# A change to a kernel

A Trainium2 kernel in raw Bass. Each change is traced through the code before it is run; then its result is given, and at the end why.

## The inputs

From the reference program:

~~~python
D_MODEL = 1024
BATCH = 1
SEQ = 256
DEPTH = 2
D_FF = 2816
N_NORMS = 6
EPS = 1e-6
HEAD_DIM = 64
CONV_CH = 512
CONV_K = 31
SWA_HQ = 8
SWA_HKV = 2
SWA_G = SWA_HQ // SWA_HKV
WINDOW = 128
BLK = 128
FOX_H = 16
AB_IN = 2 * CONV_CH + SWA_HQ * HEAD_DIM + 2 * SWA_HKV * HEAD_DIM
AB_OUT = CONV_CH + SWA_HQ * HEAD_DIM
FOX_IN = 3 * FOX_H * HEAD_DIM + FOX_H
FOX_OUT = FOX_H * HEAD_DIM
NEG = -1e30
CHUNK = 64
N_A_LAYERS = DEPTH // 2
N_B_LAYERS = DEPTH - N_A_LAYERS
A_HEADS = 8
A_DQK = D_MODEL // 16
A_DV = D_MODEL // 8
A_QK = A_HEADS * A_DQK
A_V = A_HEADS * A_DV
A_IN = 2 * A_QK + 2 * A_V + 2 * A_HEADS
B_HEADS = 16
B_DH = D_MODEL // B_HEADS
B_DIM = B_HEADS * B_DH
LEFT_CHUNKS = 8
BAND = (LEFT_CHUNKS + 1) * CHUNK
MAX_REL = 256
N_REL = 2 * MAX_REL + 1
D_FF_2 = -(-8 * D_MODEL // (3 * 256)) * 256
NEG_INIT = -1e30
_drawn_inputs = setup_inputs
def setup_inputs(seed=0):
    out = dict(first_inputs(seed))
    for name, value in second_inputs(seed + 1).items():
        if name != "x":
            out[name + "_2"] = value
    return out
def setup_inputs(seed=0):
    import zlib
    import numpy as np
    out = dict(_drawn_inputs(seed))
    spreads = {}
    factors = {'a_g_head_2': 4.106, 'b_rel_bias_2': 8.0, 'kv_norm_g_2': 5.711}
    for name, (base, spread) in spreads.items():
        noise = np.random.default_rng([zlib.crc32(name.encode()), seed]).standard_normal(out[name].shape)
        drawn = base * np.exp(spread * noise) if base else spread * noise
        out[name] = __import__('jax').numpy.asarray(drawn.astype(out[name].dtype))
    for name, factor in factors.items():
        out[name] = (out[name] * factor).astype(out[name].dtype)
    return out
~~~

## The kernel

This version passes the check below. Parts that the changes do not touch are left out, as marked.

~~~python
import itertools
from contextlib import ExitStack
import concourse.bass as bass
from concourse import mybir
F32 = mybir.dt.float32
F32R = mybir.dt.float32r
BF16 = mybir.dt.bfloat16
ALU = mybir.AluOpType
ACT = mybir.ActivationFunctionType
AX_X = mybir.AxisListType.X
P = 128
S = 256
T = S // P
D = 1024
KB = D // P
# ... lines 16 to 19 left out
RING = 3
CH = 512
CB = CH // P
TAPS = 31
# ... lines 24 to 44 left out
O_BLOCK = {SWA: 4, FOX: 0, REL: 0}
# ... lines 46 to 50 left out
PHASES = 4
TURNS = 8
PE_CB = 3
# ... lines 54 to 129 left out
        at = steps.index(s) + 1
# ... lines 131 to 148 left out
def program(nc, A, out):
# ... lines 150 to 154 left out
    with ExitStack() as ctx:
        def sb(name, shape, dt=F32):
            return ctx.enter_context(nc.sbuf_tensor(name, shape, dt))
        def sem(name):
            return ctx.enter_context(nc.semaphore(name))
# ... lines 160 to 166 left out
        xt_hi, xt_lo = xt[:, :, 0:S], xt[:, :, S:2 * S]
# ... lines 168 to 170 left out
        rstd = sb("rstd", [P, T])
# ... lines 172 to 183 left out
        r_row = sb("r_row", [P, S])
        ident = sb("ident", [P, P])
# ... lines 186 to 199 left out
        kt = sb("kt", [P, 8, S])
        dist = kt[:, 0:2, :].rearrange("p a b -> p (a b)")[:, 0:3 * P]
# ... lines 202 to 206 left out
        a_pad = sb("a_pad", [P, TAPS - 1 + S])
        xn_blocks = xn[:, :, :].rearrange("p t n -> p (t n)").rearrange("p (b n) -> p b n", n=S)
        a_late = xn_blocks[:, 0:PE_CB, :]
        acc_odd = xn_blocks[:, 3, :]
        acc = xn_blocks[:, 4:8, :]
        a_phases = mx[:, :, :].rearrange("p a b -> p (a b)")[:, 0:PE_CB * 4 * (TAPS - 1 + S)]\
# ... lines 213 to 218 stand in the diff
        o_gate = mx[:, 0:8, :].rearrange("p a b -> p (a b)").rearrange("p (t n) -> p t n", t=T)
        og_gain = kt[:, 4:8, :].rearrange("p a b -> p (a b)")
        zw = sb("zw", [P, KB, 32])
        by_32 = sb("by_32", [P, 32])
# ... lines 223 to 249 left out
        ps = ctx.enter_context(nc.psum_tensor("ps", [P, 8, 512], F32))
# ... lines 251 to 262 left out
        piece_used = sem("piece_used")
# ... lines 264 to 314 left out
        by_32_made = sem("by_32_made")
        lf_step = sem("lf_step")
        conv_turned = sem("conv_turned")
        a_made = sem("a_made")
        a_turned = sem("a_turned")
# ... lines 320 to 325 stand in the diff
        phases_padded = sem("phases_padded")
        conv_spread = sem("conv_spread")
        conv_summed = sem("conv_summed")
        conv_made = sem("conv_made")
        mean_made = sem("mean_made")
        centered = sem("centered")
        squared = sem("squared")
        var_made = sem("var_made")
        conv_rstd = sem("conv_rstd")
        conv_normed = sem("conv_normed")
# ... lines 336 to 389 left out
        def chunks_before(s):
            return sum(1 for x in steps[:steps.index(s)] if x["kind"] == "proj")
        def out_half(s, n):
            return (n // 2) ^ (s["mixer"] == SWA)
        def evacuated(n):
            chunks = [x["scaled"] for x in steps if x["kind"] == "proj"][:n]
            of = chunks[-1]
            return (proj_scaled if of else proj_read), sum(1 for c in chunks if c == of)
        r_by = lambda n: r_row[:, :].unsqueeze(1).to_broadcast([P, n, S])
# ... lines 399 to 404 stand in the diff
                return 6
            return 4 * (s["slot"] % 2)
        Z_BANK, SUMS_BANK = 2, 7
        def bank_reader(s):
            n = [x["chunk"] for x in steps if x["kind"] == "proj" and x["n"] and x["slot"] == s["slot"] - 1]
# ... lines 410 to 499 left out
        def _(pool):
# ... lines 501 to 515 left out
            const(nc.gpsimd.memset(ident[:, :], 0.0))
            select(ident[:, :], [[-1, P]], 0, 1, 1.0)
# ... lines 518 to 532 left out
            def weigh(m):
                piece = [s["piece"] for s in steps if s["kind"] == "mix" and s["mixer"] == m][0] + 1
                raw_piece, hi_piece, lo_piece = (v[piece % RING] for v in (raw, w_hi, w_lo))
                for u in range(PAIRS[m]):
                    h, pr = 2 * (PAIR0[m] + u), prob[u % 3]
                    pool.wait_ge(rmass_made, RMASS0[m] + u + 1)
                    for q in range(T):
                        cols = slice(P * q, P * q + P * (q + 1))
# ... lines 541 to 544 left out
                    if 2 <= u < 6:
                        part = slice(512 * (u - 2), 512 * (u - 1))
# ... lines 547 to 560 left out
            for cols, base in ((slice(0, P), 0), (slice(P, 3 * P), P)):
# ... lines 562 to 577 left out
            pool.dma_start(conv_rows[0:TAPS, :], A["conv_w"][0]).then_inc(small_landed, 16)
            for n, name in enumerate(("conv_b", "conv_ln_g", "conv_ln_b")):
                pool.dma_start(conv_rows[TAPS + n:TAPS + n + 1, :], A[name]).then_inc(small_landed, 16)
            pool.dma_start(sinks[:, :], spread(A["swa_sinks"][0])).then_inc(small_landed, 16)
            pool.wait_ge(consts_made, N_CONST)
            late = A["conv_w"][0][:, (CB - PE_CB) * P:CH]
            for n in range(PHASES):
                turns = len(range(n, TAPS, PHASES))
                by_group = conv_phases[0:turns, :].rearrange("q (g s c) -> q g s c", s=PHASES, c=32)
                pool.dma_start(by_group[:, :, n, :], late[n:TAPS:PHASES, :].rearrange("q (g c) -> q g c", c=32))\
                    .then_inc(small_landed, 16)
            gate_columns(FOX)
            for u, s in enumerate(gained):
                if u + 2 < len(gained):
# ... lines 592 to 606 left out
                    if s is last_gain[FOX]:
                        weigh(FOX)
                    if s is last_gain[REL]:
                        weigh(REL)
                    if s["kind"] == "pre" and s["to_swa"]:
# ... lines 612 to 623 stand in the diff
            def link(ins):
                nonlocal n_step
                n_step += 1
                ins.then_inc(act_step, 1)
            def linked():
                if n_step:
                    act.wait_ge(act_step, n_step)
            def hi(p, more=0, more_landed=0):
                slot = p % RING
                act.wait_ge(raw_landed[slot], landed(p) + more_landed)
                if p >= RING or not isinstance(more, int):
                    act.wait_ge(piece_used, p - RING + 1 + more)
                nc.scalar.copy(w_hi[slot][:, :], raw[slot][:, :]).then_inc(hi_made, 1)
            hi_upto, hi_skip = next_splits(hi)
            def border_hi(p, part):
                slot, cols = p % RING, slice(part * PIECE // 2, (part + 1) * PIECE // 2)
                act.wait_ge(raw_landed[slot], landed(p))
                act.wait_ge(piece_used, p - RING + 1)
                nc.scalar.copy(w_hi[slot][:, cols], raw[slot][:, cols]).then_inc(hi_made if part else border_hi_half, 1)
            def first_hi(k):
                part = slice(512 * k, 512 * (k + 1))
                act.wait_ge(first_landed[k], 32)
                nc.scalar.copy(w_hi[0][:, part], raw[0][:, part]).then_inc(first_hi_made if k < 3 else hi_made, 1)
            def root(src, ln, dst, eps_tile, made):
# ... lines 648 to 650 left out
                nc.scalar.activation(dst, ln, ACT.Exp, scale=-0.5).then_inc(made, 1)
            def post_square(s, t):
# ... lines 653 to 656 left out
                else:
                    act.wait_ge(piece_used, s["piece"])
# ... lines 659 to 666 left out
            def pre_square(s, t):
# ... lines 668 to 675 left out
                root(ssq[:, t:t + 1], lnv[:, t:t + 1], rstd[:, t:t + 1], epst[:, 0:1], rstd_made)
            def turn(s, *groups):
                for g in groups:
                    t, half, bank = group_place(s, g)
                    if s["kind"] == "again":
                        act.wait_ge(piece_used, s["piece"] - 1 + half)
                    act.wait_ge(turned, 4 * s["turn"] + g + 1)
                    nc.scalar.copy(xt_hi[:, 4 * half:4 * half + 4, t * P:(t + 1) * P],
# ... lines 684 to 715 left out
            def ffn(s):
                f, p = s["index"], s["piece"]
                def hidden_hi(src, dst):
                    nc.scalar.copy(dst[:, :, :], src).then_inc(ht_hi_made, 1)
                def chunk_(c, odd, more=0, more_landed=0, pieces=True, copy=False):
                    if copy:
                        act.wait_ge(piece_used, p + 4 + more)
                        nc.scalar.copy(gu_part, ps[:, GU_LOOP:GU_LOOP + 4, S:2 * S]).then_inc(gu_copied, 1)
# ... lines 724 to 732 left out
                for t, used in enumerate(((gu_tile0, f + 1), (piece_used, p + 2))):
                    act.wait_ge(*used)
                    act.wait_ge(rstd_made, T * s["stat"] + t + 1)
                    nc.scalar.activation(sg[:, t, :], ps[:, GU_BANKS[0][t], 0:FC], ACT.Silu,
                                         scale=rstd[:, t:t + 1]).then_inc(silu_made, 1)
# ... lines 738 to 740 left out
                nc.scalar.copy(r_row[:, :], ps[:, R_BANK, 0:S]).then_inc(r_row_made, 1)
# ... lines 742 to 744 left out
                chunk_(1, 1, copy=True)
                with act.Fori(2, NC - 1, 2) as c:
                    chunk_(c, 0, 3 * (c - 1), 32 * (c - 1), copy=True)
                    chunk_(c + 1, 1, 3 * c, 32 * c, copy=True)
                for k in range(2):
# ... lines 750 to 753 left out
                    nc.scalar.copy(ht_hi[0][:, k, :], hid[:, k, :]).then_inc(ht_hi_made if k else ht_hi_first_half, 1)
# ... lines 755 to 759 left out
            def proj(s):
                m, form, what, b0 = s["mixer"], s["form"], s["what"], half_of(s) if s["n"] else None
# ... lines 762 to 784 left out
                if s.get("spread"):
                    act.wait_ge(r_row_turned, s["r"] + 1)
                    nc.scalar.copy(r_row[:, :], ps[:, b0 + 2, 0:S]).then_inc(r_row_made, 1)
# ... lines 788 to 797 left out
                if s["n"]:
                    act.wait_ge(piece_used, last + 1)
                if s.get("first") and s.get("defer"):
                    act.wait_ge(rstd_made, T * (s["stat"] + 1))
                if form == "token":
                    at = 512 * int(what[1])
                    for t in range(T):
                        if what[0] == "v":
                            done = nc.scalar.mul(vt[:, t, at:at + 512], ps[:, b0 + t, :], rstd[:, t:t + 1])
                        else:
                            done = nc.scalar.activation(o_gate[:, t, at:at + 512], ps[:, b0 + t, :], ACT.Sigmoid,
                                                        scale=rstd[:, t:t + 1])
                elif form == "gates":
                    act.wait_ge(gates_made, GATES[m] + 1)
                    linked()
                    nc.scalar.copy(z_rows, ps[:, Z_BANK, 0:S]).then_inc(z_rows_made, 1)
                    hi_upto(last + RING)
                    act.wait_ge(gates_made, GATES[m] + 2)
                    for t in range(T):
                        done = nc.scalar.mul(z[:, t, :], ps[:, Z_BANK + 1, 16 * t:16 * t + 16], rstd[:, t:t + 1])
                elif form == "sums":
                    act.wait_ge(gates_made, GATES[m] + 3)
                    done = nc.scalar.copy(c_rows[:, :], ps[:, SUMS_BANK, 0:S])
# ... lines 821 to 831 left out
            def proj_swa(s):
                what, b0, last = s["what"], half_of(s), s["piece"] + s["n"] - 1
                if s["form"] == "glu":
                    g = int(what[1])
                    if g == 0:
                        act.wait_ge(conv_turned, 1)
                        nc.scalar.copy(conv_cols[:, :, :],
                                       ps[:, 7, 0:CB * (TAPS + 3)].rearrange("p (b n) -> p b n", b=CB))\
# ... lines 840 to 842 left out
                    else:
                        act.wait_ge(r_row_turned, s["r"] + 1)
                        nc.scalar.copy(r_row[:, :], ps[:, b0 + 2, 0:S]).then_inc(r_row_made, 1)
                        act.wait_ge(a_turned, 1)
                        nc.scalar.copy(a_late[:, 0, :], ps[:, 3, 0:S]).then_inc(a_late_made, 1)
                        hi_upto(last + RING - 1)
                    act.wait_ge(piece_used, last + 1)
                    if g:
                        act.wait_ge(*evacuated(s["chunk"]))
                    for t in range(T):
                        ins = nc.scalar.activation(sg[:, t, :], ps[:, b0 + t, FC:2 * FC], ACT.Sigmoid,
                                                   scale=rstd[:, t:t + 1])
# ... lines 855 to 858 left out
                elif what == "q0":
                    act.wait_ge(a_turned, 2)
                    nc.scalar.copy(a_late[:, 1:3, :], ps[:, 7, :].rearrange("p (b n) -> p b n", b=2))\
                        .then_inc(a_late_made, 1)
                    hi_upto(last + RING - 1)
                    act.wait_ge(piece_used, last + 1)
                    for odd in range(2):
                        r = slice(64 * odd, 64 * odd + 64)
                        for kv in range(2):
                            ins = nc.scalar.mul(qs[64 * kv:64 * kv + 64, odd:4:2, :],
                                                ps[r, b0 + 2 * kv:b0 + 2 * kv + 2, 0:S], DH ** -0.5)
# ... lines 870 to 879 stand in the diff
                pr = decay[u] if m == MLSTM else prob[u % 3]
                act.wait_ge(top_made, n + 1)
                if u >= 3 and m != MLSTM:
                    act.wait_ge(prob_turned, n - 2)
                if m == MLSTM:
# ... lines 885 to 889 left out
                for e in range(2):
                    for q in range(T):
                        cols = slice(P * q, P * q + P * (q + 1))
# ... lines 893 to 897 left out
            def turned_probs(m, u):
                bank = QK_BANK[u] if m == MLSTM else 4
                act.wait_ge(prob_turned, PAIR0[m] + u + 1)
                nc.scalar.copy(prob_t[u % 2][:, :, :], ps[:, bank:bank + 2, 0:3 * P]).then_inc(prob_t_made, 1)
            def values_hi(m, u):
                act.wait_ge(o_made, PAIR0[m] + u + 1)
                nc.scalar.copy(xt_hi[:, O_BLOCK[m] + u, :], ps[:, o_bank(m, u), 0:S]).then_inc(o_hi_made, 1)
# ... lines 905 to 925 left out
            def mix_swa(s):
# ... lines 927 to 938 left out
                twos = [slice(2 * g, 2 * g + 2) for g in range(2)]
# ... lines 940 to 949 left out
                for g, two in enumerate(twos):
                    act.wait_ge(conv_normed, g + 1)
                    for b in (2 * g, 2 * g + 1):
                        link(nc.scalar.activation(a_sq[:, b, :], a_in[:, b, :], ACT.Silu,
                                                  bias=conv_cols[:, b, TAPS + 2:TAPS + 3],
                                                  scale=conv_cols[:, b, TAPS + 1:TAPS + 2]))
                    linked()
                    nc.scalar.copy(xt_hi[:, two, :], a_sq[:, two, :]).then_inc(conv_hi, 1)
                nc.scalar.preload_act_table_set(TABLES)
                hi_upto(p + RING)
            def pair_squares(u):
# ... lines 961 to 974 left out
                if u % 2:
                    act.wait_ge(hs_sq, u + 1)
                    four = slice(2 * u - 2, 2 * u + 2)
# ... lines 978 to 1007 left out
        def _(dve):
# ... lines 1009 to 1021 left out
            lo_upto, lo_skip = next_splits(lo)
# ... lines 1023 to 1041 left out
            def post_half(s, t, half):
                y, xh = ps[:, 2 * t + half, :], half_cols(x, t, half)
                if s["g"] is None:
                    if t == 0:
                        dve.wait_ge(y_tile0, s["y"] + 1)
                    else:
                        dve.wait_ge(piece_used, s["piece"])
# ... lines 1049 to 1082 left out
            def turn(s, *groups):
                for g in groups:
# ... lines 1085 to 1087 left out
                    nc.vector.tensor_tensor(xt_lo[place], ps[:, bank, :].rearrange("p (k n) -> p k n", k=4),
                                            xt_hi[place].bitcast(F32), ALU.subtract).then_inc(xt_lo_made, 1)
            def norms(s):
# ... lines 1091 to 1115 left out
                lo_upto(p + RING - 1)
# ... lines 1117 to 1121 left out
            def diagonals():
                for t in range(T):
                    ins = nc.vector.tensor_scalar(r_diag[:, t, :], ident[:, :], rstd[:, t:t + 1], None, ALU.mult)
                ins.then_inc(r_diag_made, 1)
            def ffn(s):
# ... lines 1127 to 1131 left out
                def chunk_(c, odd, more=0):
                    dve.wait_ge(piece_used, p + 4 + more)
                    summed = 2 * (NC - 2) * f + 2 * (c - 1)
                    dve.wait_ge(gu_copied, (NC - 2) * f + c)
                    for n, dst in enumerate((sg, hid)):
                        if n == 1:
                            dve.wait_ge(ht_lo_made, NC * f + c)
                        two = slice(GU_LOOP + 2 * n, GU_LOOP + 2 * n + 2)
# ... lines 1140 to 1153 left out
                def last_half(k):
                    dve.wait_ge(*((piece_used, p + 3 * NC - 2) if k else (gu_first_half, f + 1)))
                    nc.vector.tensor_tensor(sg[:, k, :], ps[:, GU_LAST[k], 0:S], r_row[:, :], ALU.mult)\
# ... lines 1157 to 1159 left out
                    nc.vector.tensor_tensor(hid[:, k, :], ps[:, GU_LAST[k], S:2 * S], r_row[:, :], ALU.mult)\
# ... lines 1161 to 1168 left out
                for t in range(T):
                    dve.wait_ge(silu_made, (NC + 1) * f + t + 1)
                    nc.vector.scalar_tensor_tensor(out=hid[:, t, :], in0=ps[:, GU_BANKS[0][t], FC:2 * FC],
                                                   scalar=rstd[:, t:t + 1], in1=sg[:, t, :],
# ... lines 1173 to 1190 left out
            def taps(first, last):
                for j in range(first, last):
# ... lines 1193 to 1197 left out
                    elif j == 0:
                        ins = nc.vector.tensor_scalar(dst, shifted, tap, conv_cols[:, 0, TAPS:TAPS + 1],
# ... lines 1200 to 1203 left out
                if last == TAPS:
                    dve.wait_ge(conv_made, TAPS)
                    nc.vector.tensor_tensor(acc[:, 0, :], acc[:, 0, :], acc_odd, ALU.add).then_inc(conv_made, 1)
            def proj_swa(s):
                what, b0, last = s["what"], half_of(s), s["piece"] + s["n"] - 1
                if s["form"] == "glu":
# ... lines 1210 to 1213 left out
                    else:
                        dve.wait_ge(a_turned, 1)
                        nc.vector.tensor_copy(a_pad[:, TAPS - 1:], ps[:, 2, 0:S]).then_inc(a_made, 1)
# ... lines 1217 to 1219 left out
                    for t in range(T):
                        ins = nc.vector.scalar_tensor_tensor(out=hid[:, t, :], in0=ps[:, b0 + t, 0:FC],
                                                             scalar=rstd[:, t:t + 1], in1=sg[:, t, :],
                                                             op0=ALU.mult, op1=ALU.mult)
                    ins.then_inc(proj_scaled, 1)
                    lo_upto(last + RING - 1)
                    if g:
                        taps(5, 12)
                    if g == 0:
# ... lines 1229 to 1232 left out
                        for b in range(PE_CB):
                            ins = nc.vector.tensor_tensor(
                                conv_stand[b], ps[:, 7, S + n * b:S + n * (b + 1)].unsqueeze(2).to_broadcast([P, n, 32]),
                                by_32[:, :].unsqueeze(1).to_broadcast([P, n, 32]), ALU.mult)
                        ins.then_inc(conv_stands, 1)
# ... lines 1238 to 1250 stand in the diff
                m, form, what = s["mixer"], s["form"], s["what"]
                last = s["piece"] + s["n"] - 1
                after = steps[steps.index(s) + 1]
                if after["kind"] == "again":
                    lo_upto(last + RING - 2)
                    turn(after, 0, 1)
                    lo_upto(last + RING - 1)
                    turn(after, 2, 3)
                if what == EARLY.get(m):
                    lo_upto(last)
# ... lines 1261 to 1263 left out
                    lo_upto(last + 1)
# ... lines 1265 to 1273 left out
                    dve.wait_ge(piece_used, last + 1)
# ... lines 1275 to 1277 left out
                if decays:
                    lo_upto(last + 1)
                    for u in decays:
                        if u == 3:
                            lo_upto(last + RING - 1)
                        tops(m, u)
                if m == MLSTM and what == "v1":
                    lo_upto(last)
                    normalise(m, 0)
                    normalise(m, 1)
                    lo_upto(last + 1)
                    hs(0)
                    lo_upto(last + RING - 1)
# ... lines 1291 to 1295 left out
                if s["scaled"]:
                    lo_upto(last + (1 if decays else RING - 1))
                    blocks, at = ps[:, half_of(s):half_of(s) + 4, 0:S], 4 * int(what[1])
                    dve.wait_ge(piece_used, last + 1)
                    dve.wait_ge(r_row_made, s["r"] + 1)
                    if what[0] == "k":
                        ins = nc.vector.tensor_tensor(kt[:, at:at + 4, :], blocks, r_by(4), ALU.mult)
                    else:
                        ins = nc.vector.scalar_tensor_tensor(out=qs[:, at:at + 4, :], in0=blocks, scalar=DH ** -0.5,
                                                             in1=r_by(4), op0=ALU.mult, op1=ALU.mult)
                    ins.then_inc(proj_scaled, 1)
                if what == "q0":
                    lo_upto(last + RING - 1)
                else:
                    lo_upto(last + RING - (after["kind"] != "proj"))
                if form == "gates":
                    base = LF_STEPS * (m == MLSTM)
                    dve.wait_ge(*evacuated(s["chunk"] + 1))
# ... lines 1314 to 1347 left out
                if form == "sums":
                    dve.wait_ge(*evacuated(s["chunk"] + 1))
# ... lines 1350 to 1370 left out
                if what in ("o0", "o1"):
                    dve.wait_ge(*evacuated(s["chunk"] + 1))
# ... lines 1373 to 1422 left out
            def values_lo(m, u):
                dve.wait_ge(o_hi_made, O_PAIR0[m] + u + 1)
                kb = O_BLOCK[m] + u
# ... lines 1426 to 1588 left out
        def _(pe):
            def three(o, xh, xl, wh, wl, start, stop, stands="x"):
                for n, (a, b) in enumerate(((xh, wh), (xl, wh), (xh, wl))):
                    if stands == "w":
                        a, b = b, a
                    ins = nc.tensor.matmul(o, a, b, start=start and n == 0, stop=stop and n == 2)
                return ins
            def threes(group, stands="x", between=None):
                for n, (hi_lo_a, hi_lo_b) in enumerate(((0, 0), (1, 0), (0, 1))):
                    for o, xh, xl, wh, wl, start, stop in group:
                        a, b = (xh, xl)[hi_lo_a], (wh, wl)[hi_lo_b]
                        if stands == "w":
                            a, b = b, a
                        ins = nc.tensor.matmul(o, a, b, start=start and n == 0, stop=stop and n == 2)
                        if n == 1 and between:
                            between()
                            between = None
                return ins
            def split(p, more=0):
                pe.wait_ge(lo_made, p + 1 + more)
            def x_blocks(kb, t):
                place = (slice(None), kb, slice(t * P, (t + 1) * P))
                return xt_hi[place], xt_lo[place]
# ... lines 1612 to 1623 left out
            def half_product(o, p, half, t, ends=(0, KB - 1), part=range(4)):
                w = [v[p % RING] for v in (w_hi, w_lo)]
                for k in part:
                    kb = 4 * half + k
# ... lines 1628 to 1642 left out
            def turn_glu(g, places):
                pe.wait_ge(*evacuated(g + 1))
# ... lines 1645 to 1649 left out
            def first_product(s, banks, tile0):
                p, pre = s["piece"], steps[steps.index(s) - 1]
                turn_at = 4 * s["after_turn"]
                def blocks(t, half, part, low=False, start=False, stop=False):
# ... lines 1654 to 1659 left out
                for t in range(T):
# ... lines 1661 to 1668 left out
                    if t == 1:
                        ins.then_inc(piece_used, 1)
# ... lines 1671 to 1684 left out
                ins.then_inc(piece_used, 1)
# ... lines 1686 to 1691 left out
            def opening_product(s, banks):
                pre = steps[steps.index(s) - 1]
                def blocks(t, half, part, low=False, start=False, stop=False):
# ... lines 1695 to 1715 left out
                blocks(1, 0, 1).then_inc(piece_used, 1)
# ... lines 1717 to 1724 left out
                blocks(0, 1, 0, low=True, stop=True).then_inc(gu_tile0, 1)
                blocks(1, 1, 0, low=True, stop=True).then_inc(piece_used, 1)
# ... lines 1727 to 1732 left out
            def ffn(s):
                f, p = s["index"], s["piece"]
                def last_gate_up(q):
                    for half in range(2):
                        slot = (q + half) % RING
                        split(q + half)
                        for bs in ((0, 1, 2, 3),) if half == 0 else ((0, 2), (1, 3)):
                            for k in range(4):
                                kb = 4 * half + k
                                col = [slice(512 * k + b * P, 512 * k + (b + 1) * P) for b in range(4)]
                                ins = threes([(ps[:, GU_LAST[b % 2], (b // 2) * S:(b // 2 + 1) * S],
                                               xt_hi[:, kb, :], xt_lo[:, kb, :], w_hi[slot][:, col[b]],
                                               w_lo[slot][:, col[b]], (kb, b // 2) == (0, 0),
                                               (kb, b // 2) == (KB - 1, 1)) for b in bs], stands="w")
                            if bs == (0, 2):
                                ins.then_inc(gu_first_half, 1)
                        ins.then_inc(piece_used, 1)
                def gate_up(q, more=0, first=False):
                    groups = ((1, 3), (0, 2)) if first else ((0, 1, 2, 3),)
                    for half in range(2):
                        slot = (q + half) % RING
                        col = lambda k, b: slice(512 * k + b * P, 512 * k + (b + 1) * P)
# ... lines 1755 to 1762 left out
                        for k, b in itertools.product(range(4), range(4)):
                            ins = nc.tensor.matmul(ps[:, GU_LOOP + b, 0:S], w_lo[slot][:, col(k, b)],
                                                   xt_hi[:, 4 * half + k, :], start=False, stop=half == 1 and k == 3)
                        ins.then_inc(piece_used, 1)
                        if first and half == 0:
                            rows_between()
                def down_block(q, k, t, odd, start=False, stop=False, between=None):
                    h = (slice(None), k, slice(t * P, (t + 1) * P))
                    col = [slice(k * D + n * 512, k * D + (n + 1) * 512) for n in range(2)]
                    return threes([(ps[:, 2 * t + n, :], ht_hi[odd][h], ht_lo[odd][h], w_hi[q % RING][:, col[n]],
                                    w_lo[q % RING][:, col[n]], start and k == 0, stop and k == 1)
                                   for n in range(2)], between=between)
                def down(chunk, q, odd, more=0, start=False):
# ... lines 1776 to 1780 left out
                    ins.then_inc(piece_used, 1)
# ... lines 1782 to 1785 left out
                def rows_between():
                    pe.wait_ge(hid_made, (NC + 1) * f + T)
                    for k in range(2):
                        for t in range(T):
                            ins = nc.tensor.transpose(ps[:, HT_BANK, k * S + t * P:k * S + (t + 1) * P],
                                                      hid[:, t, k * P:(k + 1) * P], ident[:, :])
# ... lines 1792 to 1816 left out
                down_block(q, 1, 1, 1).then_inc(piece_used, 1)
                down_block(q + 1, 0, 1, 0)
                pre = steps[steps.index(s) + 2]
                down_block(q + 1, 1, 1, 0, stop=True,
                           between=(lambda: turn(pre, 0)) if pre["kind"] == "pre" else None).then_inc(piece_used, 1)
# ... lines 1822 to 1828 left out
            def proj(s):
                m, form, what, b0, p = s["mixer"], s["form"], s["what"], half_of(s) if s["n"] else None, s["piece"]
                if s["n"] and bank_reader(s):
                    pe.wait_ge(*evacuated(bank_reader(s)))
                if what in ("v0", "a0"):
                    first_product(s, (b0, b0 + 1), False)
# ... lines 1835 to 1838 left out
                if what == "q0" and m == SWA:
                    pe.wait_ge(a_made, 1)
                    pe.wait_ge(a_late_made, 1)
                    pe.wait_ge(conv_stands, 1)
                elif what == "kv":
                    pe.wait_ge(a_late_made, 2)
                    pe.wait_ge(r_row_made, s["r"] + 1)
                if form == "gates":
                    pe.wait_ge(consts_made, N_CONST)
                    pe.wait_ge(zw_landed, 32 * (1 + (m == MLSTM)))
                    for n, (first, xs) in enumerate(itertools.product((0, 4), (xt_hi, xt_lo))):
# ... lines 1850 to 1853 left out
                elif form == "sums":
                    pe.wait_ge(lf_made, 1 + (m == MLSTM))
                    last = m != MLSTM
                    for t in range(T):
# ... lines 1858 to 1861 left out
                        if m == MLSTM:
                            ins = nc.tensor.matmul(o, ig[:, t, :], ident[:, :], start=False, stop=True)
                    ins.then_inc(gates_made, 1)
                elif form == "both":
                    split(p)
                    slot = p % RING
# ... lines 1868 to 1878 stand in the diff
                else:
                    if m == MLSTM and what in ("q0", "v1"):
                        pe.wait_ge(prob_made, PAIR0[m] + (1 if what == "q0" else 3))
                    for half in range(2):
                        slot = (p + half) % RING
# ... lines 1884 to 1887 left out
                        for two, k in ((two, k) for two in ((0, 2) if by_two else (0,)) for k in range(4)):
                            if two and k == 0:
                                pe.wait_ge(xt_lo_made, 4 * (s["after_turn"] + 1))
                            kb = 4 * half + k
                            ends = (kb == 0, kb == KB - 1)
                            cols = slice(512 * k, 512 * (k + 1))
                            wh, wl = w_hi[slot][:, cols], w_lo[slot][:, cols]
                            if form in ("token", "glu"):
                                ins = threes([(ps[:, b0 + t, :], *x_blocks(kb, t), wh, wl, *ends)
                                              for t in range(T)])
                                if kb == 1 and steps[steps.index(s) - 1]["form"] == "gates":
                                    z_by_token(m)
                            else:
                                ins = threes([(ps[:, b0 + b, 0:S], xt_hi[:, kb, :], xt_lo[:, kb, :],
                                               wh[:, b * P:(b + 1) * P], wl[:, b * P:(b + 1) * P], *ends)
                                              for b in range(two, two + 2 if by_two else 4)], stands="w")
# ... lines 1904 to 1907 left out
                        ins.then_inc(piece_used, 1)
                        if half == 0 and s.get("spread"):
                            rows_of_root(s, b0 + 2)
                        if half == 0 and what == "a1":
                            turn_glu(0, (ps[:, 2, 0:S], ps[:, 3, 0:S]))
                        if half == 0 and after["kind"] == "again":
                            pe.wait_ge(*evacuated(s["chunk"]))
# ... lines 1915 to 1917 left out
            def last_queries(s):
                m, p, b0 = s["mixer"], s["piece"], half_of(s)
                def blocks(half, k, bs):
                    slot, kb = (p + half) % RING, 4 * half + k
                    col = [slice(512 * k + b * P, 512 * k + (b + 1) * P) for b in range(4)]
                    return threes([(ps[:, b0 + b // 2, (b % 2) * S:(b % 2 + 1) * S], xt_hi[:, kb, :], xt_lo[:, kb, :],
                                    w_hi[slot][:, col[b]], w_lo[slot][:, col[b]], (kb, b % 2) == (0, 0),
                                    (kb, b % 2) == (KB - 1, 1)) for b in bs], stands="w")
                split(p)
                for k in range(4):
                    ins = blocks(0, k, (0, 2, 1, 3))
                    if k == 3:
                        ins.then_inc(piece_used, 1)
                    if k == 0:
                        pe.wait_ge(*evacuated(s["chunk"]))
# ... lines 1933 to 1936 left out
                for k in range(4):
                    ins = blocks(1, k, (0, 1))
# ... lines 1939 to 1943 left out
                for k in range(4):
                    ins = blocks(1, k, (2, 3))
# ... lines 1946 to 1950 left out
                ins.then_inc(piece_used, 1)
            def pairs_inside(s, half, k):
                at = (s["what"], half, k)
                if at in (("k0", 0, 3), ("q0", 0, 3), ("v1", 0, 1)):
                    pe.wait_ge(*evacuated(s["chunk"]))
# ... lines 1956 to 1966 left out
                    turn_probs(s, 0)
                elif at == ("v1", 0, 3):
                    values(MLSTM, 0)
                    turn_probs(s, 1)
# ... lines 1971 to 1979 stand in the diff
                    for c in range(4):
                        at = PHASES * q
                        ins = nc.tensor.matmul(ps[32 * c:32 * c + 32, CONV_BANKS[b], 0:S],
                                               conv_stand[b][:, TURNS * c + q, :], a_phases[:, b, c, at:at + S],
                                               start=q == 0, stop=q == TURNS - 1)
# ... lines 1985 to 1993 stand in the diff
                conv_block(1)
                turn_probs(s, 1)
                scores(SWA, 3)
                conv_block(2)
                pe.wait_ge(conv_made, TAPS + 1 + 2)
                values(SWA, 0)
                turn_probs(s, 2)
                pe.wait_ge(conv_made, TAPS + 1 + 3)
# ... lines 2002 to 2015 left out
                ins.then_inc(piece_used, 1)
                pe.wait_ge(conv_rstd, 1)
                out_piece(o, 1)
            rows = [slice(64 * e, 64 * e + 64) for e in range(2)]
# ... lines 2020 to 2026 left out
            def qk(u):
                if u == 2:
                    pe.wait_ge(prob_t_made, PAIR0[MLSTM] + 2)
                products(qs[:, u, :], kt[:, u, :], QK_BANK[u], True, True).then_inc(qk_made, 1)
            def scores(m, u):
                n, kb = PAIR0[m] + u, 0 if m == SWA else u
# ... lines 2033 to 2053 left out
                ins = products(qs[:, u, :], kt[:, kb, :], bank0, m == REL, m != FOX)
                if m == FOX:
                    ins = products(aug_h[u % 2], aug_k, bank0, False, True)
                ins.then_inc(scores_made, 1)
            def turn_probs(s, u):
# ... lines 2059 to 2065 stand in the diff
                pr = decay[u] if m == MLSTM else prob[u % 3]
                bank = QK_BANK[u] if m == MLSTM else 4
                for e in range(2):
                    for g in range(3):
                        ins = nc.tensor.transpose(ps[:, bank + e, g * P:(g + 1) * P],
                                                  pr[:, e, g * P:(g + 1) * P], ident[:, :])
                ins.then_inc(prob_turned, 1)
            def values(m, u):
# ... lines 2074 to 2087 left out
                else:
                    if u >= 2:
                        pe.wait_ge(o_lo_made, O_PAIR0[m] + u - 1)
                    for c, qt, key in SEGMENTS:
                        for e in range(2):
                            c0 = (e if m == SWA else 2 * u + e) * DH
                            v = v_swa if m == SWA else vt
# ... lines 2095 to 2097 left out
            def mix(s):
                m = s["mixer"]
                U = PAIRS[m]
                for k in range(2, U):
# ... lines 2102 to 2108 left out
                    if k == 2:
                        pe.wait_ge(*evacuated(chunks_before(s)))
# ... lines 2111 to 2115 left out
            def mix_mlstm(s):
                q, half = s["out"]["piece"], out_half(s["out"], 0)
                ends = (4 * half, None)
                qk(2)
                turn(s, 0, 1)
                pe.wait_ge(*evacuated(chunks_before(s)))
# ... lines 2122 to 2125 left out
                half_product(ps[:, 0, :], q, half, 0, ends)
# ... lines 2127 to 2129 left out
                half_product(ps[:, 1, :], q + 1, half, 0, ends)
                pe.wait_ge(xt_lo_made, 4 * s["turn"] + 2)
                values(MLSTM, 3)
                half_product(ps[:, 2, :], q, half, 1, ends).then_inc(piece_used, 1)
                half_product(ps[:, 3, :], q + 1, half, 1, ends, range(3))
                turn(s, 2, 3)
                half_product(ps[:, 3, :], q + 1, half, 1, ends, range(3, 4)).then_inc(piece_used, 1)
            def late_low(o, p, half, t, x_first):
# ... lines 2138 to 2140 left out
                for n, (part, w) in enumerate(passes):
# ... lines 2142 to 2145 left out
                    for k in range(4):
                        ins = nc.tensor.matmul(o, x_blocks(4 * half + k, t)[part], w[:, 512 * k:512 * (k + 1)],
# ... lines 2148 to 2156 left out
            def out_piece(s, n, tiles=range(T)):
# ... lines 2158 to 2161 left out
                if t == T - 1:
                    ins.then_inc(piece_used, 1)
            def out_(s):
# ... lines 2165 to 2173 left out
                for t, n in ((0, 0), (0, 1), (1, 0), (1, 1)):
                    o, ends, early = ps[:, 2 * t + n, :], (None, 4 * half + 3), ()
# ... lines 2176 to 2189 left out
                    if t == 1:
                        ins.then_inc(piece_used, 1)
# ... lines 2192 to 2232 left out
~~~

## The check

Each version is built for the chip and then run in the instruction-level simulator with its race detector on. The run must end, and the outputs must be finite and agree with the reference within bounds. A version can fail by a data race, a semaphore race, a deadlock, NaN or inf, wrong values, a read of memory that it has not written, or a refusal by the build. The simulator fills memory that was never written with NaN and refuses most reads of bytes that still belong to an earlier tile. The race detector takes semaphore waits and drains, with what follows from them, as order. Queue order serves between TensorE's matmuls and transposes, except in the row-tile case below; on another engine it does not order a compute instruction's write after an earlier compute instruction's read, whatever the distance. It also counts as data races, when nothing orders them, two engines on one PSUM bank and 32-partition quadrant, reads included; two matmuls from different row tiles of one tiling mode into one bank and quadrant; and two Pool instructions in which different Q7 cores both read or both write the same 16 partitions, the cores being counted from each operand's start partition. A wait on an engine's compute instruction covers its earlier compute instructions. Most reads of SBUF or PSUM bytes last written under another tensor's name are refused, padding included.

## Change 1, to the kernel above

~~~diff
--- before.py
+++ after.py
@@ -213,6 +213,7 @@
             .rearrange("p (b c n) -> p b c n", b=PE_CB, c=4)
         conv_stand = [v.rearrange("p (g n) -> p g n", n=32) for v in (vt[:, 0, :], vt[:, 1, :], junk[:, :])]
         conv_phases = qs[0:TURNS, 0:2 * PE_CB, :].rearrange("p a b -> p (a b)")
+        v_swa_t = kt[:, 1, :]
         v_swa = qs[:, 4, :].rearrange("p (t n) -> p t n", t=T)
         conv_rows = kt[0:TAPS + 3, 4:6, :].rearrange("p a b -> p (a b)")
         conv_cols = sb("conv_cols", [P, CB, TAPS + 3])
@@ -320,6 +321,8 @@
         a_late_made = sem("a_late_made")
         glu_gated = sem("glu_gated")
         q_copied = sem("q_copied")
+        k_swa_made = sem("k_swa_made")
+        v_swa_turned = sem("v_swa_turned")
         v_swa_made = sem("v_swa_made")
         conv_ready = sem("conv_ready")
         conv_stands = sem("conv_stands")
@@ -399,6 +402,7 @@
         def o_bank(m, u):
             return 7 - u % 2 if m == SWA else 6 + u % 2
         MEAN_BANK, VAR_BANK = 1, 3
+        V_SWA_BANK = 5
         CONV_BANKS = (6, 7, 6)
         def half_of(s):
             if s["mixer"] == MLSTM and s["what"] == "v1" or s["what"] == EARLY.get(s["mixer"]):
@@ -612,12 +616,13 @@
                         for pad in (slice(0, TAPS - 1), slice(S + TAPS - PHASES, S + TAPS - 1)):
                             nc.gpsimd.memset(a_phases[:, :, :, pad], 0.0).then_inc(phases_padded, 1)
                         pool.wait_ge(phases_padded, 2)
-                        pool.wait_ge(a_late_made, 2)
-                        for c in range(4):
-                            for n in range(PHASES):
-                                at = TAPS - 1 - n
-                                pool.dma_start(a_phases[32 * n:32 * n + 32, :, c, at:at + S],
-                                               a_late[32 * c:32 * c + 32, :, :]).then_inc(conv_spread, 16)
+                        for made, blocks in ((1, slice(0, 1)), (2, slice(1, PE_CB))):
+                            pool.wait_ge(a_late_made, made)
+                            for c in range(4):
+                                for n in range(PHASES):
+                                    at = TAPS - 1 - n
+                                    pool.dma_start(a_phases[32 * n:32 * n + 32, blocks, c, at:at + S],
+                                                   a_late[32 * c:32 * c + 32, blocks, :]).then_inc(conv_spread, 16)
         @block.scalar
         def _(act):
             n_step = 0
@@ -870,10 +875,9 @@
                     ins.then_inc(q_copied, 1)
                     hi_upto(last + RING)
                 else:
-                    act.wait_ge(piece_used, last + 1)
-                    for t in range(T):
-                        ins = nc.scalar.mul(v_swa[:, t, :], ps[:, b0 + 2 + t, 0:P], rstd[:, t:t + 1])
-                    ins.then_inc(v_swa_made, 1)
+                    act.wait_ge(v_swa_turned, 1)
+                    nc.scalar.copy(v_swa[:, :, :], ps[:, V_SWA_BANK, 0:S].rearrange("p (t n) -> p t n", t=T))\
+                        .then_inc(v_swa_made, 1)
             def probs(m, u):
                 n, h = PAIR0[m] + u, 2 * (PAIR0[m] + u)
                 bank0 = DECAY_BANK[u] if m == MLSTM else 2 * (u % 2)
@@ -1238,13 +1242,14 @@
                     lo_upto(last + RING)
                 elif what == "q0":
                     taps(12, TAPS)
-                    lo_upto(last + RING - 1)
                     dve.wait_ge(q_copied, 1)
                     dve.wait_ge(r_row_made, s["r"] + 1)
                     nc.vector.tensor_tensor(qs[:, 0:4, :], qs[:, 0:4, :], r_by(4), ALU.mult).then_inc(proj_scaled, 1)
                 else:
                     dve.wait_ge(piece_used, last + 1)
                     nc.vector.tensor_tensor(kt[:, 0, :], ps[:, b0, 0:S], r_row[:, :], ALU.mult)\
+                        .then_inc(k_swa_made, 1)
+                    nc.vector.tensor_tensor(v_swa_t, ps[:, b0 + 1, 0:S], r_row[:, :], ALU.mult)\
                         .then_inc(proj_scaled, 1)
                     lo_upto(last + RING - 1)
             def proj(s):
@@ -1868,11 +1873,9 @@
                     wh, wl = (w[slot][:, :].rearrange("p (k n) -> p k n", k=KB) for w in (w_hi, w_lo))
                     for kb in range(KB):
                         ends = (kb == 0, kb == KB - 1)
-                        three(ps[:, b0, 0:S], xt_hi[:, kb, :], xt_lo[:, kb, :], wh[:, kb, 0:P], wl[:, kb, 0:P],
-                              *ends, stands="w")
-                        for t in range(T):
-                            ins = three(ps[:, b0 + 2 + t, 0:P], *x_blocks(kb, t), wh[:, kb, P:2 * P],
-                                        wl[:, kb, P:2 * P], *ends)
+                        ins = threes([(ps[:, b0 + b, 0:S], xt_hi[:, kb, :], xt_lo[:, kb, :],
+                                       wh[:, kb, b * P:(b + 1) * P], wl[:, kb, b * P:(b + 1) * P], *ends)
+                                      for b in range(2)], stands="w")
                     ins.then_inc(piece_used, 1)
                 elif what == EARLY.get(m):
                     last_queries(s)
@@ -1971,9 +1974,8 @@
                 elif at == ("v1", 1, 0):
                     values(MLSTM, 1)
             def conv_block(b):
-                if b == 0:
-                    pe.wait_ge(conv_spread, 16 * 4 * PHASES)
-                    pe.wait_ge(v_swa_made, 1)
+                if b < 2:
+                    pe.wait_ge(conv_spread, 16 * 4 * PHASES * (b + 1))
                 if b == 2:
                     pe.wait_ge(conv_made, TAPS + 1 + 1)
                 for q in range(TURNS):
@@ -1985,9 +1987,14 @@
                 ins.then_inc(conv_summed, 1)
             def mix_swa(s):
                 o, q, half = s["out"], s["out"]["piece"], out_half(s["out"], 0)
-                pe.wait_ge(*evacuated(chunks_before(s)))
+                pe.wait_ge(k_swa_made, 1)
                 scores(SWA, 0)
                 scores(SWA, 1)
+                pe.wait_ge(*evacuated(chunks_before(s)))
+                for t in range(T):
+                    ins = nc.tensor.transpose(ps[:, V_SWA_BANK, t * P:(t + 1) * P], v_swa_t[:, t * P:(t + 1) * P],
+                                              ident[:, :])
+                ins.then_inc(v_swa_turned, 1)
                 conv_block(0)
                 turn_probs(s, 0)
                 scores(SWA, 2)
@@ -2059,7 +2066,7 @@
                 m = s["mixer"]
                 n = PAIR0[m] + u
                 if m == SWA and u == 0:
-                    pe.wait_ge(*evacuated(chunks_before(s)))
+                    pe.wait_ge(v_swa_made, 1)
                 if m != MLSTM and u:
                     pe.wait_ge(prob_t_made, n)
                 pe.wait_ge(prob_normed, n + 1)
~~~

### Trace

1. The hunks in order.
- View `v_swa_t = kt[:, 1, :]`.
- Semaphores `k_swa_made` and `v_swa_turned`.
- Constant `V_SWA_BANK = 5`.
- Pool: the spread DMAs split by block, 16 after `a_late_made` 1 and 16 after `a_late_made` 2, all incrementing `conv_spread` by 16.
- ScalarE `kv`: waits `v_swa_turned`, copies bank 5 into `v_swa`, increments `v_swa_made`.
- VectorE: one `lo_upto` gone from `q0`; `kv` scales bank b0 into `kt[:, 0, :]` and bank b0+1 into `kt[:, 1, :]`.
- TensorE "both" form: two transposed blocks in banks b0 and b0+1.
- `conv_block`: waits `conv_spread` at 256 for b = 0 and 512 for b = 1; its `v_swa_made` wait is gone.
- `mix_swa`: waits `k_swa_made`, runs two scores, waits for evacuation, then transposes V into bank 5.
- `turn_probs(s, 0)`: waits `v_swa_made`.

2. `v_swa_t` bytes. `dist` covers the first 384 columns of `kt` blocks 0 and 1, so the new write covers `dist` columns 256 to 383. Do readers of `dist` still need them? The old code already overwrote columns 0 to 255 at the same place in the program. The code that uses `dist` is left out, and nothing printed shows a reader later than this point. `conv_rows` is in blocks 4 and 5, so it is untouched. The writer is VectorE, and the first reader is the TensorE transpose behind `evacuated(chunks_before(s))`, which counts the new `proj_scaled` increment placed on the V product. That read is ordered.

3. "Both" product. With the four SWA projections on slots 0 to 3, `kv` has b0 = 4. K goes to bank 4 and V^T to bank 5, [128, 256] fp32 each, with start at kb = 0 and stop at kb = 7. The groups are in separate banks, so neither `start` clears the other's written bits. The tuples have the seven fields that `threes` unpacks, and `stands="w"` makes the weights stationary, giving channels on partitions. The scaling runs along tokens, so `r_row` is the right factor for V^T. Two transposes of 128 columns restore token rows, and the `(t n)` rearrangement in the copy matches. The values are right.

4. Early scores. Is `qs` complete when `scores(SWA, 0)` runs? VectorE scales `qs` in `q0` before it issues the K product that increments `k_swa_made`, and a wait on that instruction covers earlier ones. The scores use banks 0 to 3 by `2 * (u % 2)`. `q0`'s blocks there were copied by ScalarE before `q_copied`, on which VectorE waited. While VectorE may still read bank 5, TensorE writes only banks 0 to 3. No collision follows.

5. Bank 5 and `v_swa`. The transposes follow the evacuation wait. ScalarE reads bank 5 after `v_swa_turned`. The next TensorE write to bank 5 is `turn_probs(s, 0)`, using banks 4 and 5, now after `v_swa_made`. `conv_block(0)` in between writes bank 6. Values are consumed later still, so the removed wait in `conv_block` loses nothing.

6. Progress. Can ScalarE at `v_swa_turned` block its producer? TensorE needs `k_swa_made` and `proj_scaled`, both from VectorE after `piece_used`. Let `q0` end at piece e. VectorE finished lows to e+1 in `a1` by `lo_upto(last + RING)`, so piece e+1 of `kv` is split without the deleted call. VectorE's `kv` call asks for pieces to e+3, and ScalarE's `hi_upto(last + RING)` in `q0` already asks for e+3. No cycle appears in the printed lines.

7. Spread DMAs. Group one moves block 0 with 4·4 = 16 DMAs, 16·16 = 256 increments. Group two moves blocks 1 and 2 with another 256. The first trip writes `a_phases[0:32, 0:1, 0, 30:286]`, the last trip of group one `a_phases[96:128, 0:1, 3, 27:283]`. The pads were memset and `phases_padded` 2 awaited. The source is covered by `a_late_made` 1 for block 0 and 2 for the rest. Addresses are fine.

8. Semaphore count. `conv_block(0)` waits `conv_spread` ≥ 16·4·4·1 = 256. Can group two contribute before group one is done? Between the groups Pool executes only `pool.wait_ge(a_late_made, 2)`. That increment comes from ScalarE after `a_turned` 2, which comes from TensorE's second GLU turn around `q0`; `kv` waits it. Nothing printed on that path waits on `conv_spread`. TensorE's first wait on it is in `mix_swa`, after `kv` had already required `a_late_made` ≥ 2. So group two is released before TensorE reaches the 256 wait, and all 32 DMAs may be in flight.

9. Does one Pool queue give completion order? The Trainium skill's DMA page says that each engine's completion is separate, that two DMAs through the same engine are not ordered, and that two DMAs in flight on one semaphore can fill each other's count. Take group one's last DMA with 15 of its 16 increments, total 255, and one early increment of group two: the value is 256 while a share of block 0 is missing. The wait is met by different increments. The old code waited for the full total of its only DMAs, 256, which admits no such substitution.

10. Consequence in `conv_block(0)`. Its moving operand `a_phases[:, 0, c, at:at + S]` can be read while a group-one DMA still writes it. The `512` wait for b = 1 equals the full total and is sound, as is b = 2 after it, but it comes too late for block 0.

11. Weighing. Layout, banks, V transposition and progress close. The ambiguous 256 wait exists on every schedule, because no line orders group two's increments after it or after group one's completion. The matching data hazard on `a_phases` follows from the same ambiguous wait. The forecast is a semaphore race on `conv_spread`.

Verdict before the run: it fails with a semaphore race (chance of passing: 12 in 100).

### Result

The version failed with a semaphore race.

~~~text
SemaphoreRace: PE (I-5494) waits for semaphore $177 conv_spread >= 256, which can be met by Pool (I-737) (incremented it to 16), Pool (I-738) (incremented it to 32), Pool (I-739) (incremented it to 48), Pool (I-740) (incremented it to 64), Pool (I-741) (incremented it to 80), Pool (I-742) (incremented it to 96), Pool (I-743) (incremented it to 112), Pool (I-744) (incremented it to 128), Pool (I-745) (incremented it to 144), Pool (I-746) (incremented it to 160), Pool (I-747) (incremented it to 176), Pool (I-748) (incremented it to 192), Pool (I-749) (incremented it to 208), Pool (I-750) (incremented it to 224), Pool (I-751) (incremented it to 240), Pool (I-752) (incremented it to 256) and also by Pool (I-754) (incremented it to 272), Pool (I-755) (incremented it to 288), Pool (I-756) (incremented it to 304), Pool (I-757) (incremented it to 320), Pool (I-758) (incremented it to 336), Pool 
~~~

## Trying a fix

Steps 8 to 10 found this fault. PE (I-5494) is the `conv_block(0)` wait for `conv_spread` >= 256; Pool (I-737) to (I-752) are the 16 block 0 DMAs it means, and those from (I-754) on are the second group. The message is cut at (I-758).

~~~diff
--- before.py
+++ after.py
@@ -619,4 +619,6 @@
                         for made, blocks in ((1, slice(0, 1)), (2, slice(1, PE_CB))):
                             pool.wait_ge(a_late_made, made)
+                            if made == 2:
+                                pool.wait_ge(conv_spread, 16 * 4 * PHASES)
                             for c in range(4):
                                 for n in range(PHASES):
~~~

Pool now issues the second group only after all 256 increments of the first have landed, so the uncounted increments are ordered after the counted ones. The 512 wait still equals the full total. Pool waits only for DMAs it already issued, so no cycle arises, and no semaphore or buffer is added. The remaining risk is a fault hidden until now: a left-out reader of `dist` or a left-out wait on `conv_spread` that still expects 256 to cover every block. Chance of passing: 85 in 100.

The patched version passed the check.

The run confirms that no race on `conv_spread` remains in the simulator and that none of the hidden faults named in the forecast shows; the patched version was not run on a chip. The patch cures the fault but adds more order than the data need: the groups write different blocks of `a_phases`, yet Pool now holds the second until the first has landed. It gives up their overlap in flight. Another place to mend is the semaphore: one per group.

## Why change 1 failed

For a wait for at least a count made up by DMAs in flight, an increment that it does not count is safe only when ordered after the wait or after the increments that it counted; here it was ordered after neither. The message shows this, and the Trainium skill's DMA page gives the ground for a chip, where `conv_block(0)` could read `a_phases` too early. The kernel before the change had one group and waited for its whole total.

The trace in hindsight. The forecast before the change was right. Steps 8 and 9 decided it, and both hold. The recount gives 16 DMAs and 256 per group, 512 in all. Step 2 (later readers of `dist`), step 3 (`b0 = 4`) and step 6 (how far the `lo_upto` calls reach) rested on left-out lines. The patched version keeps the V transposition, bank 5, the early scores and the removed `lo_upto`, so its pass settles those doubts for the simulator. The data hazard on `a_phases` in step 10 goes with the same patch, since 256 now means that block 0 has landed.

To carry over. When one batch of DMAs is split so that a consumer may start after the first part, check whether the later part can increment the same semaphore both before that partial wait passes and before the first part has landed; if it can, the partial total does not identify which DMAs landed. It is enough that the later increments are ordered after the wait or after the increments that the wait counts.
